# A change to a kernel

A Trainium2 kernel in Tile. Each change is traced through the code before it is run; then its result is given, and at the end why.

## The inputs

From the reference program:

~~~python
D_MODEL = 2048
BATCH = 1
SEQ = 256
DEPTH = 1
GRID_W = 64
HEAD_DIM = 128
N_HEADS = D_MODEL // HEAD_DIM
N_HEADS_NA = N_HEADS // 4
N_HEADS_DIL = N_HEADS - N_HEADS_NA
W_NA = N_HEADS_NA * HEAD_DIM
W_DIL = N_HEADS_DIL * HEAD_DIM
NA_ROWS = 8
NA_COLS = 16
NA_QCOLS = 16
NA_KCOLS = NA_QCOLS + NA_COLS
DIL_PAIRS = ((128, 1), (512, 4), (2048, 16))
D_FF = 5632
PLE_DIM = 256
ROPE_THETA = 10000.0
EPS = 1e-6
NEG = -1e30
kernel_name = "hymba_style_na_dilated_macaron_encoder"
_drawn_inputs = setup_inputs
def setup_inputs(seed: int = 0) -> dict:
    key = jax.random.key(seed)
    ks = jax.random.split(key, 24)
    D = D_MODEL
    f32 = jnp.float32
    def nrm(k, shape, scale):
        return jax.random.normal(k, shape, f32) * scale
    def gain(k):
        return 1.0 + 0.05 * jax.random.normal(k, (DEPTH, D), f32)
    return {
        "x": nrm(ks[0], (BATCH, SEQ, D), 1.0),
        "p": nrm(ks[1], (DEPTH, BATCH, SEQ, PLE_DIM), 1.0),
        "ffn1_pre_g": gain(ks[2]),
        "ffn1_w_gate": nrm(ks[3], (DEPTH, D, D_FF), D ** -0.5),
        "ffn1_w_up": nrm(ks[4], (DEPTH, D, D_FF), D ** -0.5),
        "ffn1_w_down": nrm(ks[5], (DEPTH, D_FF, D), D_FF ** -0.5),
        "ffn1_post_g": gain(ks[6]),
        "mix_pre_g": gain(ks[7]),
        "w_qkv": nrm(ks[8], (DEPTH, D, 3 * D), D ** -0.5),
        "na_rpb": nrm(ks[9], (DEPTH, N_HEADS_NA, 2 * NA_ROWS - 1, 2 * NA_COLS - 1), 0.1),
        "out_g": gain(ks[10]),
        "w_o": nrm(ks[11], (DEPTH, D, D), D ** -0.5),
        "mix_post_g": gain(ks[12]),
        "ffn2_pre_g": gain(ks[13]),
        "ffn2_w_gate": nrm(ks[14], (DEPTH, D, D_FF), D ** -0.5),
        "ffn2_w_up": nrm(ks[15], (DEPTH, D, D_FF), D ** -0.5),
        "ffn2_w_down": nrm(ks[16], (DEPTH, D_FF, D), D_FF ** -0.5),
        "ffn2_post_g": gain(ks[17]),
        "ple_pre_g": gain(ks[18]),
        "w_ple_gate": nrm(ks[19], (DEPTH, D, D), D ** -0.5),
        "w_ple_proj": nrm(ks[20], (DEPTH, PLE_DIM, D), PLE_DIM ** -0.5),
        "ple_post_g": gain(ks[21]),
    }
def setup_inputs(seed=0):
    import zlib
    import numpy as np
    out = dict(_drawn_inputs(seed))
    spreads = {}
    factors = {'ffn2_pre_g': 2.84, 'ffn2_post_g': 4.12, 'ple_pre_g': 18.896, 'ple_post_g': 3.03}
    for name, (base, spread) in spreads.items():
        noise = np.random.default_rng([zlib.crc32(name.encode()), seed]).standard_normal(out[name].shape)
        drawn = base * np.exp(spread * noise) if base else spread * noise
        out[name] = __import__('jax').numpy.asarray(drawn.astype(out[name].dtype))
    for name, factor in factors.items():
        out[name] = (out[name] * factor).astype(out[name].dtype)
    return out
~~~

## The kernel

This version passes the check below.

~~~python
from contextlib import ExitStack
import concourse.bass as bass
import concourse.tile as tile
from concourse import mybir
from concourse.masks import make_identity
from concourse._compat import with_exitstack
F32 = mybir.dt.float32
F32R = mybir.dt.float32r
AF = mybir.ActivationFunctionType
ALU = mybir.AluOpType
AX = mybir.AxisListType
PSUM = bass.MemoryType.PSUM
P = 128
D = 2048
S = 256
NT = S // P
DFF = 5632
PLE = 256
HD = 128
GW = 64
NB = 512
KB = NB // P
EPS = 1e-6
FF_GROUPS = (4, 4, 3)
SUPER = 8
MID = 3
BIG = 3.0e38
@with_exitstack
def encoder_layer(ctx: ExitStack, tc: tile.TileContext, a: dict, out: bass.AP):
    nc = tc.nc
    const = ctx.enter_context(tc.tile_pool(name="const", bufs=1))
    resid = ctx.enter_context(tc.tile_pool(name="resid", bufs=1))
    acts = ctx.enter_context(tc.tile_pool(name="acts", bufs=1))
    wpool = ctx.enter_context(tc.tile_pool(name="wpool", bufs=3))
    gpool = ctx.enter_context(tc.tile_pool(name="gpool", bufs=3))
    work = ctx.enter_context(tc.tile_pool(name="work", bufs=2))
    small = ctx.enter_context(tc.tile_pool(name="small", bufs=4))
    ps_acc = ctx.enter_context(tc.tile_pool(name="ps_acc", bufs=4, space=PSUM))
    ps_tr = ctx.enter_context(tc.tile_pool(name="ps_tr", bufs=2, space=PSUM))
    ps_o = ctx.enter_context(tc.tile_pool(name="ps_o", bufs=2, space=PSUM))
    ident = const.tile([P, P], F32, name="ident")
    make_identity(nc, ident)
    mhalf = const.tile([P, 16], F32, name="mhalf")
    nc.gpsimd.memset(mhalf, -0.5)
    def load_pairs(w, r0, nk, c0, g):
        pairs = []
        for k0 in range(0, nk, 4):
            n = min(4, nk - k0)
            raw = wpool.tile([P, 4, NB], F32, name="raw", bufs=3)
            rows_ = w[r0 + k0 * P : r0 + (k0 + n) * P, c0 : c0 + NB]
            raw_loads.append(nc.sync.dma_start(raw[:, :n], rows_.rearrange("(k p) n -> p k n", p=P)))
            for j in range(0, n, 2):
                wh = wpool.tile([P, 2, NB], F32R, name="wh", bufs=7)
                wl = wpool.tile([P, 2, NB], F32R, name="wl", bufs=7)
                if g is None:
                    nc.scalar.copy(wh, raw[:, j : j + 2])
                    nc.vector.tensor_tensor(wl, raw[:, j : j + 2], wh.bitcast(F32), op=ALU.subtract)
                else:
                    for i in range(min(2, n - j)):
                        k = r0 // P + k0 + j + i
                        nc.scalar.activation(wh[:, i], raw[:, j + i], AF.Copy, scale=g[:, k : k + 1])
                        nc.vector.scalar_tensor_tensor(
                            wl[:, i], raw[:, j + i], g[:, k : k + 1], wh[:, i].bitcast(F32),
                            op0=ALU.mult, op1=ALU.subtract,
                        )
                pairs.append((wh, wl))
        return pairs
    later, raw_loads = [], []
    def product(
        acc, lhs, w, r0, c0, g=None, first=True, last=True, steps=None, ahead=None, mid=None, jobs=True
    ):
        nk = len(lhs)
        s0 = 0
        for n in steps or [nk % SUPER] * (nk % SUPER > 0) + [SUPER] * (nk // SUPER):
            if ahead is not None:
                ahead(s0)
            pairs = load_pairs(w, r0 + s0 * P, n, c0, g)
            for t in range(NT):
                tok = slice(t * P, (t + 1) * P)
                for k in range(n):
                    if mid is not None and t == NT - 1 and s0 + n == nk and k == n - MID:
                        mid()
                    wh, wl = pairs[k // 2]
                    xh, xl = lhs[s0 + k]
                    lead = first and s0 + k == 0
                    tail = last and s0 + k == nk - 1
                    nc.tensor.matmul(acc[t], xh[:, tok], wh[:, k % 2], start=lead, stop=False)
                    nc.tensor.matmul(acc[t], xl[:, tok], wh[:, k % 2], start=False, stop=False)
                    nc.tensor.matmul(acc[t], xh[:, tok], wl[:, k % 2], start=False, stop=tail)
            s0 += n
            if jobs:
                for job in later:
                    job()
                later.clear()
    def accs(name):
        return [ps_acc.tile([P, NB], F32, name=f"{name}{t}", tag="acc") for t in range(NT)]
    def gain(g, c0, name):
        t = gpool.tile([P, NB], F32, name=name, tag="gain")
        nc.sync.dma_start(t, bass.AP(tensor=g.tensor, offset=g.offset + c0, ap=[[0, P], [1, NB]]))
        return t
    def rsqrt_mean(v, n, scale):
        m = small.tile([P, 1], F32, name="m")
        r = small.tile([P, 1], F32, name="r", bufs=30)
        c = scale * scale
        nc.vector.tensor_reduce(m, v, axis=AX.X, op=ALU.add)
        nc.gpsimd.tensor_scalar(m, m, c / n, c * EPS, op0=ALU.mult, op1=ALU.add)
        nc.gpsimd.tensor_tensor(r, m, mhalf[:, :1], op=ALU.pow)
        return r
    def squares(x, acc_col):
        sq = work.tile([P, NB], F32, name="sq", tag="sq")
        nc.scalar.activation(sq, x, AF.Square, accum_out=acc_col)
    def transposed_split(x, hi, lo, t):
        tr = ps_tr.tile([P, KB, P], F32, name="tr", tag="tr")
        for k in range(KB):
            nc.tensor.transpose(tr[:, k], x[:, k * P : (k + 1) * P], ident)
        tok = slice(t * P, (t + 1) * P)
        nc.scalar.copy(hi[:, :, tok], tr)
        nc.vector.tensor_tensor(lo[:, :, tok], tr, hi[:, :, tok].bitcast(F32), op=ALU.subtract)
    def new_split(pool, name, bufs):
        hi = pool.tile([P, KB, S], F32R, name=f"{name}_h", tag=f"{name}_h", bufs=bufs)
        lo = pool.tile([P, KB, S], F32R, name=f"{name}_l", tag=f"{name}_l", bufs=bufs)
        return hi, lo
    def rows(blocks):
        return [(hi[:, k], lo[:, k]) for hi, lo in blocks for k in range(KB)]
    h = resid.tile([P, NT, D], F32, name="h")
    row_g = const.tile([P, 5, D // P], F32, name="row_g")
    nc.sync.dma_start(row_g, a["row_gT"].rearrange("p (i k) -> p i k", i=5))
    xT = a["xT"].rearrange("(k p) s -> p k s", p=P)
    x_blocks = [new_split(acts, "u", D // NB) for _ in range(D // NB)]
    def load_x(k):
        if k % 2:
            return
        hi, lo = (u[:, k % KB : k % KB + 2] for u in x_blocks[k // KB])
        xb = work.tile([P, 2, S], F32, name="xb", tag="hg")
        nc.sync.dma_start(xb, xT[:, k : k + 2])
        nc.scalar.copy(hi, xb)
        nc.vector.tensor_tensor(lo, xb, hi.bitcast(F32), op=ALU.subtract)
    def load_h(k):
        t = k // KB - NT
        if t < 0:
            return
        with tc.issue_after(raw_loads[-1].ins):
            nc.sync.dma_start(h[:, t], a["x"][t * P : (t + 1) * P])
    def prenorm_factor(t):
        ss = small.tile([P, D // NB], F32, name="ssh")
        for b in range(D // NB):
            squares(h[:, t, b * NB : (b + 1) * NB], ss[:, b : b + 1])
        return rsqrt_mean(ss, D, 1.0)
    def residual(fg, ssf, scale, blocks, rs):
        blocks += [new_split(acts, "u", D // NB) for _ in range(D // NB)]
        r = []
        for b0 in range(0, D // NB, 2):
            for t in range(NT):
                if b0 == 0:
                    r.append(rsqrt_mean(ssf[t], D, scale))
                for b in range(b0, b0 + 2):
                    cols = slice(b * NB, (b + 1) * NB)
                    nc.vector.scalar_tensor_tensor(
                        h[:, t, cols], fg[:, t, cols], r[t], h[:, t, cols], op0=ALU.mult, op1=ALU.add
                    )
                    transposed_split(h[:, t, cols], *blocks[b], t)
                yield
        later.append(lambda: rs.extend(prenorm_factor(t) for t in range(NT)))
    def square_sums():
        return [small.tile([P, D // NB], F32, name="ssf") for _ in range(NT)]
    def swiglu(pool, f, ssf, res, blocks, rs, g_pre, w_gate, w_up, w_down, g_post):
        lhs = rows(blocks)
        f0 = 0
        for gi, ng in enumerate(FF_GROUPS):
            hid = []
            for nb in range(f0, f0 + ng):
                gate, up = accs("gate"), accs("up")
                gs = []
                def gate_out():
                    for t in range(NT):
                        s = pool.tile([P, NB], F32, name="sig")
                        nc.scalar.activation(s, gate[t], AF.Sigmoid, scale=rs[t])
                        y = pool.tile([P, NB], F32, name="gs", bufs=3)
                        nc.vector.scalar_tensor_tensor(
                            y, gate[t], rs[t], s, op0=ALU.mult, op1=ALU.mult
                        )
                        gs.append(y)
                if rs is None:
                    steps = [1, 1] + [2] * 7
                    product(gate, lhs, w_gate, 0, nb * NB, g=g_pre, steps=steps, ahead=load_x)
                    product(up, lhs, w_up, 0, nb * NB, g=g_pre, steps=[4] * 4, ahead=load_h)
                    rs = [prenorm_factor(t) for t in range(NT)]
                    gate_out()
                else:
                    product(gate, lhs, w_gate, 0, nb * NB, g=g_pre)
                    gate_out()
                    product(up, lhs, w_up, 0, nb * NB, g=g_pre)
                split = new_split(pool, "hid", 4)
                for t in range(NT):
                    y = pool.tile([P, NB], F32, name="hm")
                    nc.vector.scalar_tensor_tensor(y, up[t], rs[t], gs[t], op0=ALU.mult, op1=ALU.mult)
                    later.append(lambda y=y, split=split, t=t: transposed_split(y, *split, t))
                hid.append(split)
            last = gi == len(FF_GROUPS) - 1
            hrows = rows(hid)
            for b in range(D // NB):
                gp = gain(g_post, b * NB, "g_post") if last else None
                acc = accs("down")
                def down_out(t):
                    f_t = f[:, t, b * NB : (b + 1) * NB]
                    if gi == 0:
                        nc.scalar.copy(f_t, acc[t])
                    else:
                        nc.vector.tensor_tensor(f_t, f_t, acc[t], op=ALU.add)
                    if last:
                        squares(f_t, ssf[t][:, b : b + 1])
                        nc.vector.tensor_tensor(f_t, f_t, gp, op=ALU.mult)
                def mid():
                    down_out(0)
                    if last and b == D // NB - 1:
                        next(res)
                product(acc, hrows, w_down, f0 * NB, b * NB, mid=mid)
                down_out(1)
            f0 += ng
    with tc.tile_pool(name="ffn1", bufs=2) as pool:
        f = pool.tile([P, NT, D], F32, name="f", bufs=1)
        ssf, u_blocks, u_rs = square_sums(), [], []
        res = residual(f, ssf, 2.0, u_blocks, u_rs)
        swiglu(
            pool, f, ssf, res, x_blocks, None, row_g[:, 0],
            a["ffn1_w_gate"], a["ffn1_w_up"], a["ffn1_w_down"], a["ffn1_post_g"],
        )
        list(res)
    rs = u_rs
    mix = ctx.enter_context(ExitStack())
    pool = mix.enter_context(tc.tile_pool(name="mix", bufs=1))
    with ExitStack() as att:
        mconst = att.enter_context(tc.tile_pool(name="mconst", bufs=1))
        attn = att.enter_context(tc.tile_pool(name="attn", bufs=1))
        dil_bias = mconst.tile([P, NT, S], F32, name="dil_bias")
        nc.sync.dma_start(dil_bias, a["dil_bias"].rearrange("(t p) k -> p t k", p=P))
        na_mask = attn.tile([P, NT, S], F32, name="na_mask", tag="y", bufs=2)
        nc.sync.dma_start(na_mask, a["na_mask"].rearrange("(t p) k -> p t k", p=P))
        na_bias = [
            pool.tile([P, KB, S], F32, name="na_bias", tag=f"hid_{x}", bufs=4) for x in "hl"
        ]
        for t in range(NT):
            nc.sync.dma_start(na_bias[t], a["na_bias"][t * P : (t + 1) * P].rearrange("p (h k) -> p h k", h=KB))
            mask = na_mask[:, t].unsqueeze(1).broadcast_to([P, KB, S])
            nc.vector.tensor_tensor(na_bias[t], na_bias[t], mask, op=ALU.add)
        rope = mconst.tile([P, NT, 2, HD], F32, name="rope")
        nc.sync.dma_start(rope, a["rope"].rearrange("(t p) c d -> p t c d", p=P))
        lhs = rows(u_blocks)
        rq = []
        def query_factor():
            for t in range(NT):
                r = small.tile([P, 1], F32, name="rq", bufs=2)
                nc.vector.tensor_scalar(r, rs[t], HD**-0.5, 0.0, op0=ALU.mult, op1=ALU.add)
                rq.append(r)
        later.append(query_factor)
        def heads_transposed(acc, fac, rotate, name):
            hi, lo = (attn.tile([P, KB, S], F32R, name=f"{name}_{x}") for x in "hl")
            def turn(y, t):
                tr = ps_tr.tile([P, KB, P], F32, name="tr", tag="tr")
                for k in range(KB):
                    nc.tensor.transpose(tr[:, k], y[:, k].rearrange("p a d -> p (a d)"), ident)
                tok = slice(t * P, (t + 1) * P)
                nc.scalar.copy(hi[:, :, tok], tr)
                nc.vector.tensor_tensor(lo[:, :, tok], tr, hi[:, :, tok].bitcast(F32), op=ALU.subtract)
            for t in range(NT):
                y = attn.tile([P, KB, 2, HD // 2], F32, name="y", tag="y", bufs=2)
                src = acc[t].rearrange("p (h a d) -> p h a d", a=2, d=HD // 2)
                if rotate:
                    z = work.tile([P, KB, 2, HD // 2], F32, name="z", tag="sq")
                    cos = rope[:, t, 0].unsqueeze(1).broadcast_to([P, KB, HD])
                    nsin = rope[:, t, 1, : HD // 2].unsqueeze(1).broadcast_to([P, KB, HD // 2])
                    sin = rope[:, t, 1, HD // 2 :].unsqueeze(1).broadcast_to([P, KB, HD // 2])
                    nc.vector.scalar_tensor_tensor(
                        y.rearrange("p h a d -> p h (a d)"), acc[t].rearrange("p (h d) -> p h d", d=HD),
                        fac[t], cos, op0=ALU.mult, op1=ALU.mult,
                    )
                    nc.vector.scalar_tensor_tensor(
                        z[:, :, 0], src[:, :, 1], fac[t], nsin, op0=ALU.mult, op1=ALU.mult
                    )
                    nc.vector.scalar_tensor_tensor(
                        z[:, :, 1], src[:, :, 0], fac[t], sin, op0=ALU.mult, op1=ALU.mult
                    )
                    nc.vector.tensor_tensor(y, y, z, op=ALU.add)
                else:
                    nc.scalar.activation(y, src, AF.Copy, scale=fac[t])
                later.append(lambda y=y, t=t: turn(y, t))
            return hi, lo
        def attend(qT, kT, v, bias, o_split):
            for t in range(NT):
                tok = slice(t * P, (t + 1) * P)
                o = ps_o.tile([P, KB, HD], F32, name="o")
                den = small.tile([P, KB], F32, name="den")
                for h0 in range(0, KB, 2):
                    sc = ps_tr.tile([P, 2, S], F32, name="sc", tag="tr")
                    pr = attn.tile([P, 2, S], F32, name="pr", bufs=2)
                    for j in range(2):
                        hh = h0 + j
                        for i, (x, y) in enumerate(((0, 0), (1, 0), (0, 1))):
                            nc.tensor.matmul(
                                sc[:, j], qT[x][:, hh, tok], kT[y][:, hh], start=i == 0, stop=i == 2
                            )
                    for j in range(2):
                        hh = h0 + j
                        sb = attn.tile([P, S], F32, name="sb", bufs=2)
                        nmax = small.tile([P, 1], F32, name="nmax")
                        nc.vector.tensor_tensor_reduce(
                            sb, sc[:, j], bias(t, hh), -1.0, BIG,
                            op0=ALU.add, op1=ALU.min, accum_out=nmax,
                        )
                        nc.scalar.activation(
                            pr[:, j], sb, AF.Exp, bias=nmax, scale=-1.0, accum_out=den[:, hh : hh + 1]
                        )
                    pt = ps_tr.tile([P, 2, NT, P], F32, name="pt", tag="tr")
                    for j in range(2):
                        for kt in range(NT):
                            nc.tensor.transpose(pt[:, j, kt], pr[:, j, kt * P : (kt + 1) * P], ident)
                    pts = attn.tile([P, 2, NT, P], F32, name="pts", bufs=2)
                    nc.scalar.copy(pts, pt)
                    for j in range(2):
                        hh = h0 + j
                        for kt in range(NT):
                            nc.tensor.matmul(
                                o[:, hh], pts[:, j, kt], v[:, kt, hh * HD : (hh + 1) * HD],
                                start=kt == 0, stop=kt == NT - 1,
                            )
                sq = work.tile([P, KB, HD], F32, name="sq", tag="sq")
                nc.scalar.activation(sq, o, AF.Square)
                ss = small.tile([P, KB], F32, name="sso")
                nc.vector.tensor_reduce(ss, sq, axis=AX.X, op=ALU.add)
                d2 = small.tile([P, KB], F32, name="d2")
                nc.vector.scalar_tensor_tensor(d2, den, HD * EPS, den, op0=ALU.mult, op1=ALU.mult)
                nc.vector.tensor_tensor(ss, ss, d2, op=ALU.add)
                nc.vector.tensor_scalar(ss, ss, 1.0 / HD, 0.0, op0=ALU.mult, op1=ALU.add)
                ro = small.tile([P, KB], F32, name="ro")
                nc.gpsimd.tensor_tensor(ro, ss, mhalf[:, :KB], op=ALU.pow)
                on = work.tile([P, KB, HD], F32, name="on", tag="hg")
                nc.vector.tensor_tensor(
                    on, o, ro.unsqueeze(2).broadcast_to([P, KB, HD]), op=ALU.mult
                )
                on = on.rearrange("p h d -> p (h d)")
                later.append(lambda on=on, t=t: transposed_split(on, *o_split, t))
        w_na, w_dil = 4 * HD, 12 * HD
        o_blocks = []
        for g in range(4):
            if g == 0:
                c = (0, w_na, 2 * w_na)
            else:
                c = tuple(3 * w_na + i * w_dil + (g - 1) * NB for i in range(3))
            acc = accs("q")
            product(acc, lhs, a["w_qkv"], 0, c[0], g=row_g[:, 1])
            qT = heads_transposed(acc, rq, g > 0, "qT")
            acc = accs("k")
            product(acc, lhs, a["w_qkv"], 0, c[1], g=row_g[:, 1])
            kT = heads_transposed(acc, rs, g > 0, "kT")
            acc = accs("v")
            product(acc, lhs, a["w_qkv"], 0, c[2], g=row_g[:, 1])
            v = attn.tile([P, NT, NB], F32, name="v")
            for t in range(NT):
                nc.scalar.activation(v[:, t], acc[t], AF.Copy, scale=rs[t])
            o_split = new_split(pool, "hid", 4)
            if g == 0:
                bias = lambda t, hh: na_bias[t][:, hh]
            else:
                bias = lambda t, hh: dil_bias[:, t]
            attend(qT, kT, v, bias, o_split)
            o_blocks.append(o_split)
    lhs = rows(o_blocks)
    pool2 = mix.enter_context(tc.tile_pool(name="mix_f", bufs=1))
    f = pool2.tile([P, NT, D], F32, name="f")
    ssf, u_blocks, rs = square_sums(), [], []
    res = residual(f, ssf, 1.0, u_blocks, rs)
    early = 12
    def mix_out(b, acc, t, gp):
        squares(acc[t], ssf[t][:, b : b + 1])
        nc.vector.tensor_tensor(f[:, t, b * NB : (b + 1) * NB], acc[t], gp, op=ALU.mult)
    started = []
    for b in range(2):
        acc = accs("mo")
        product(acc, lhs[:early], a["w_o"], 0, b * NB, g=row_g[:, 4], last=False, jobs=b > 0)
        started.append(acc)
    for b in range(D // NB):
        gp = gain(a["mix_post_g"], b * NB, "g_post")
        acc = started[b] if b < 2 else accs("mo")
        def mid():
            mix_out(b, acc, 0, gp)
            if b == D // NB - 1:
                next(res)
        k0 = early if b < 2 else 0
        product(acc, lhs[k0:], a["w_o"], k0 * P, b * NB, g=row_g[:, 4], first=k0 == 0, mid=mid)
        mix_out(b, acc, 1, gp)
    list(res)
    mix.close()
    ffn2 = ctx.enter_context(ExitStack())
    f_pool = ffn2.enter_context(tc.tile_pool(name="f2", bufs=1, side="right"))
    p_h = work.tile([P, PLE // P, S], F32R, name="p_h", tag="hg")
    p_l = work.tile([P, PLE // P, S], F32R, name="p_l", tag="hg")
    with tc.tile_pool(name="ffn2", bufs=2) as pool:
        pT = pool.tile([P, PLE // P, S], F32, name="pT", tag="hm")
        nc.sync.dma_start(pT, a["pT"].rearrange("(k p) s -> p k s", p=P))
        nc.scalar.copy(p_h, pT)
        nc.vector.tensor_tensor(p_l, pT, p_h.bitcast(F32), op=ALU.subtract)
        f = f_pool.tile([P, NT, D], F32, name="f")
        ssf, ple_blocks, ple_rs = square_sums(), [], []
        res = residual(f, ssf, 2.0, ple_blocks, ple_rs)
        swiglu(
            pool, f, ssf, res, u_blocks, rs, row_g[:, 2],
            a["ffn2_w_gate"], a["ffn2_w_up"], a["ffn2_w_down"], a["ffn2_post_g"],
        )
    pool = ctx.enter_context(tc.tile_pool(name="ple", bufs=1))
    p_rows = [(p_h[:, k], p_l[:, k]) for k in range(PLE // P)]
    pp = []
    for b in range(D // NB):
        acc = accs("pp")
        product(acc, p_rows, a["w_ple_proj"], 0, b * NB)
        for t in range(NT):
            y = pool.tile([P, NB], F32, name="pp", bufs=NT * D // NB)
            nc.scalar.copy(y, acc[t])
            pp.append(y)
    list(res)
    ffn2.close()
    rs = ple_rs
    lhs = rows(ple_blocks)
    z = pool.tile([P, NT, D], F32, name="z")
    ssz = square_sums()
    for b in range(D // NB):
        cols = slice(b * NB, (b + 1) * NB)
        gp = gain(a["ple_post_g"], b * NB, "g_post")
        acc = accs("pg")
        product(acc, lhs, a["w_ple_gate"], 0, b * NB, g=row_g[:, 3])
        for t in range(NT):
            s = pool.tile([P, NB], F32, name="sig", bufs=2)
            nc.scalar.activation(s, acc[t], AF.Sigmoid, scale=rs[t])
            nc.vector.tensor_tensor(s, s, pp[b * NT + t], op=ALU.mult)
            squares(s, ssz[t][:, b : b + 1])
            nc.vector.tensor_tensor(z[:, t, cols], s, gp, op=ALU.mult)
    for t in range(NT):
        r = rsqrt_mean(ssz[t], D, 1.0)
        for b in range(D // NB):
            cols = slice(b * NB, (b + 1) * NB)
            nc.vector.scalar_tensor_tensor(
                z[:, t, cols], z[:, t, cols], r, h[:, t, cols], op0=ALU.mult, op1=ALU.add
            )
            nc.sync.dma_start(out[t * P : (t + 1) * P, cols], z[:, t, cols])
def _shape_constants():
    import numpy as np
    inv = np.float32(10000.0) ** (-np.arange(0, HD, 2, dtype=np.float32) / np.float32(HD))
    ang = np.arange(S, dtype=np.float32)[:, None] * inv.astype(np.float32)[None, :]
    cos, sin = np.cos(ang).astype(np.float32), np.sin(ang).astype(np.float32)
    rope = np.stack([cos, cos, -sin, sin], axis=1).reshape(S, 2, HD)
    i, j = np.arange(S)[:, None], np.arange(S)[None, :]
    count = np.zeros((S, S), np.int64)
    for window, dil in ((128, 1), (512, 4), (2048, 16)):
        reach = window // (2 * dil)
        count += ((i - j) % dil == 0) & (np.abs(i // dil - j // dil) <= reach)
    dil_bias = np.where(count > 0, np.log(np.maximum(count, 1)), -1e30).astype(np.float32)
    qc, kc = np.arange(S)[:, None] % GW, np.arange(S)[None, :] % GW
    q0 = np.clip(qc - 8, 0, GW - 16)
    na_mask = np.where((kc >= q0) & (kc < q0 + 16), 0.0, -1e30).astype(np.float32)
    return {"rope": rope, "dil_bias": dil_bias, "na_mask": na_mask}
def _bias_rows(rpb):
    import numpy as np
    i, j = np.arange(S)[:, None], np.arange(S)[None, :]
    dr = j // GW - i // GW + 7
    dc = np.clip(j % GW - i % GW + 15, 0, 30)
    return rpb[:, dr, dc].transpose(1, 0, 2).reshape(S, -1)
_WEIGHTS = [
    "ffn1_w_gate", "ffn1_w_up", "ffn1_w_down", "w_qkv", "w_o",
    "ffn2_w_gate", "ffn2_w_up", "ffn2_w_down", "w_ple_gate", "w_ple_proj",
]
_ROW_GAINS = ["ffn1_pre_g", "mix_pre_g", "ffn2_pre_g", "ple_pre_g", "out_g"]
_GAINS = ["ffn1_post_g", "mix_post_g", "ffn2_post_g", "ple_post_g"]
def kernel(**inputs):
    import numpy as np
    import concourse.bacc as bacc
    from concourse.bass_utils import run_bass_kernel_spmd
    x = np.asarray(inputs["x"])[0]
    arrays = {
        "x": x,
        "xT": x.T,
        "pT": np.asarray(inputs["p"])[0, 0].T,
        "row_gT": np.concatenate(
            [np.asarray(inputs[n])[0].reshape(D // P, P).T for n in _ROW_GAINS], axis=1
        ),
        "na_bias": _bias_rows(np.asarray(inputs["na_rpb"])[0]),
    }
    for name in _WEIGHTS + _GAINS:
        arrays[name] = np.asarray(inputs[name])[0]
    arrays.update(_shape_constants())
    arrays = {k: np.ascontiguousarray(v) for k, v in arrays.items()}
    nc = bacc.Bacc("TRN2", target_bir_lowering=False, num_devices=1, dynamic_dma_scratch_size=2048)
    aps = {
        k: nc.dram_tensor(f"in_{k}", v.shape, mybir.dt.from_np(v.dtype), kind="ExternalInput").ap()
        for k, v in arrays.items()
    }
    out = nc.dram_tensor("out", (S, D), F32, kind="ExternalOutput").ap()
    with tile.TileContext(nc) as tc:
        encoder_layer(tc, aps, out)
    r = run_bass_kernel_spmd(nc, [{f"in_{k}": v for k, v in arrays.items()}], core_ids=[0])
    return r.results[0]["out"].reshape(1, S, D)
~~~

## The check

Each version is built for the chip and then run in the instruction-level simulator with its race detector on. The run must end, and the outputs must be finite and agree with the reference within bounds. A version can fail by a data race, a semaphore race, a deadlock, NaN or inf, wrong values, a read of memory that it has not written, or a refusal by the build. The simulator fills memory that was never written with NaN and refuses most reads of bytes that still belong to an earlier tile. Tile gives a tile its slot at its first write; tiles of one tag take their slots in the order in which the code first writes them, while other ready work may be reordered; a deadlock over slots is found when the kernel is built.

## Change 1, to the kernel above

~~~diff
--- before.py
+++ after.py
@@ -21,7 +21,7 @@
 NB = 512
 KB = NB // P
 EPS = 1e-6
-FF_GROUPS = (4, 4, 3)
+FF_GROUPS = (3, 3, 3, 2)
 SUPER = 8
 MID = 3
 BIG = 3.0e38
@@ -32,66 +32,128 @@
     resid = ctx.enter_context(tc.tile_pool(name="resid", bufs=1))
     acts = ctx.enter_context(tc.tile_pool(name="acts", bufs=1))
     wpool = ctx.enter_context(tc.tile_pool(name="wpool", bufs=3))
-    gpool = ctx.enter_context(tc.tile_pool(name="gpool", bufs=3))
+    gpool = ctx.enter_context(tc.tile_pool(name="gpool", bufs=1))
     work = ctx.enter_context(tc.tile_pool(name="work", bufs=2))
     small = ctx.enter_context(tc.tile_pool(name="small", bufs=4))
-    ps_acc = ctx.enter_context(tc.tile_pool(name="ps_acc", bufs=4, space=PSUM))
+    ps_acc = ctx.enter_context(tc.tile_pool(name="ps_acc", bufs=6, space=PSUM))
     ps_tr = ctx.enter_context(tc.tile_pool(name="ps_tr", bufs=2, space=PSUM))
-    ps_o = ctx.enter_context(tc.tile_pool(name="ps_o", bufs=2, space=PSUM))
     ident = const.tile([P, P], F32, name="ident")
     make_identity(nc, ident)
     mhalf = const.tile([P, 16], F32, name="mhalf")
     nc.gpsimd.memset(mhalf, -0.5)
-    def load_pairs(w, r0, nk, c0, g):
-        pairs = []
+    def load_rows(w, r0, n, c0, pool=wpool, bufs=3):
+        raw = pool.tile([P, 4, NB], F32, name="raw", bufs=bufs)
+        rows_ = w[r0 : r0 + n * P, c0 : c0 + NB]
+        raw_loads.append(nc.sync.dma_start(raw[:, :n], rows_.rearrange("(k p) n -> p k n", p=P)))
+        return raw
+    def split(raw):
+        n = raw.shape[1]
+        wh = wpool.tile([P, 2, NB], F32R, name="wh", bufs=6)
+        wl = wpool.tile([P, 2, NB], F32R, name="wl", bufs=6)
+        nc.scalar.copy(wh[:, :n], raw)
+        nc.vector.tensor_tensor(wl[:, :n], raw, wh[:, :n].bitcast(F32), op=ALU.subtract)
+        return [(wh[:, i], wl[:, i]) for i in range(n)]
+    def load_parts(w, r0, nk, c0):
+        parts = []
         for k0 in range(0, nk, 4):
             n = min(4, nk - k0)
-            raw = wpool.tile([P, 4, NB], F32, name="raw", bufs=3)
-            rows_ = w[r0 + k0 * P : r0 + (k0 + n) * P, c0 : c0 + NB]
-            raw_loads.append(nc.sync.dma_start(raw[:, :n], rows_.rearrange("(k p) n -> p k n", p=P)))
+            raw = load_rows(w, r0 + k0 * P, n, c0)
             for j in range(0, n, 2):
-                wh = wpool.tile([P, 2, NB], F32R, name="wh", bufs=7)
-                wl = wpool.tile([P, 2, NB], F32R, name="wl", bufs=7)
-                if g is None:
-                    nc.scalar.copy(wh, raw[:, j : j + 2])
-                    nc.vector.tensor_tensor(wl, raw[:, j : j + 2], wh.bitcast(F32), op=ALU.subtract)
-                else:
-                    for i in range(min(2, n - j)):
-                        k = r0 // P + k0 + j + i
-                        nc.scalar.activation(wh[:, i], raw[:, j + i], AF.Copy, scale=g[:, k : k + 1])
-                        nc.vector.scalar_tensor_tensor(
-                            wl[:, i], raw[:, j + i], g[:, k : k + 1], wh[:, i].bitcast(F32),
-                            op0=ALU.mult, op1=ALU.subtract,
-                        )
-                pairs.append((wh, wl))
-        return pairs
-    later, raw_loads = [], []
+                parts += split(raw[:, j : min(j + 2, n)])
+        return parts
+    def mac(acc, xs, parts, first=False, last=False):
+        for i, ((xh, xl), (wh, wl)) in enumerate(zip(xs, parts)):
+            lead, tail = first and i == 0, last and i == len(parts) - 1
+            nc.tensor.matmul(acc, xh, wh, start=lead, stop=False)
+            nc.tensor.matmul(acc, xl, wh, start=False, stop=False)
+            nc.tensor.matmul(acc, xh, wl, start=False, stop=tail)
+    def of_tile(lhs, t):
+        tok = slice(t * P, (t + 1) * P)
+        return [(hi[:, tok], lo[:, tok]) for hi, lo in lhs]
+    later, raw_loads, ffn_pool = [], [], [None]
     def product(
-        acc, lhs, w, r0, c0, g=None, first=True, last=True, steps=None, ahead=None, mid=None, jobs=True
+        acc, lhs, w, r0, c0, first=True, last=True, steps=None, ahead=None, mid=None, jobs=True
     ):
         nk = len(lhs)
         s0 = 0
         for n in steps or [nk % SUPER] * (nk % SUPER > 0) + [SUPER] * (nk // SUPER):
             if ahead is not None:
                 ahead(s0)
-            pairs = load_pairs(w, r0 + s0 * P, n, c0, g)
+            parts = load_parts(w, r0 + s0 * P, n, c0)
             for t in range(NT):
-                tok = slice(t * P, (t + 1) * P)
-                for k in range(n):
-                    if mid is not None and t == NT - 1 and s0 + n == nk and k == n - MID:
-                        mid()
-                    wh, wl = pairs[k // 2]
-                    xh, xl = lhs[s0 + k]
-                    lead = first and s0 + k == 0
-                    tail = last and s0 + k == nk - 1
-                    nc.tensor.matmul(acc[t], xh[:, tok], wh[:, k % 2], start=lead, stop=False)
-                    nc.tensor.matmul(acc[t], xl[:, tok], wh[:, k % 2], start=False, stop=False)
-                    nc.tensor.matmul(acc[t], xh[:, tok], wl[:, k % 2], start=False, stop=tail)
+                xs = of_tile(lhs[s0 : s0 + n], t)
+                lead, tail = first and s0 == 0, last and s0 + n == nk
+                cut = n - MID if mid is not None and t == NT - 1 and s0 + n == nk else 0
+                if cut > 0:
+                    mac(acc[t], xs[:cut], parts[:cut], first=lead)
+                    lead = False
+                if mid is not None and t == NT - 1 and s0 + n == nk:
+                    mid()
+                cut = max(cut, 0)
+                mac(acc[t], xs[cut:], parts[cut:], first=lead, last=tail)
             s0 += n
             if jobs:
-                for job in later:
-                    job()
-                later.clear()
+                run_later()
+    def run_later():
+        for job in later:
+            job()
+        later.clear()
+    def pair_product(lhs, sums, wa, ca, wb, cb):
+        a11, a12 = of_tile(lhs[:2], 0), of_tile(lhs[2:4], 0)
+        a22 = of_tile(lhs[2:4], 1)
+        s1, s2, s3, s4 = sums
+        nk = len(lhs)
+        def bank(x):
+            return ps_acc.tile([P, NB], F32, name=f"pair_{x}", tag="acc")
+        def part(name):
+            return ffn_pool[0].tile([P, NB], F32, name=name, tag="part", bufs=6)
+        def add(out_, x, y):
+            nc.vector.tensor_tensor(out_, x, y, op=ALU.add)
+        def rest(w, k, c, accs_, first=False, last=False):
+            parts = load_parts(w, k * P, 4, c)
+            for t, acc in accs_:
+                mac(acc, of_tile(lhs[k : k + 4], t), parts, first=first, last=last)
+        ra = load_rows(wa, 0, 4, ca, pool=ffn_pool[0], bufs=2)
+        rb = load_rows(wb, 0, 4, cb, pool=ffn_pool[0], bufs=2)
+        x = bank("x")
+        mac(x, a11, split(ra[:, :2]), first=True, last=True)
+        p1 = part("p1")
+        nc.scalar.copy(p1, x)
+        add(ra[:, :2], ra[:, :2], rb[:, :2])
+        x = bank("x")
+        mac(x, s1, split(ra[:, :2]), first=True, last=True)
+        r5 = part("r5")
+        nc.scalar.copy(r5, x)
+        v, z = bank("v"), bank("z")
+        rest(wb, 4, cb, [(1, v), (0, z)], first=True)
+        run_later()
+        add(ra[:, :2], ra[:, :2], rb[:, 2:])
+        x = bank("x")
+        mac(x, s2, split(ra[:, :2]), first=True, last=True)
+        w_ = part("w")
+        add(w_, x, p1)
+        mac(z, s4, split(rb[:, 2:]))
+        add(rb[:, 2:], rb[:, :2], rb[:, 2:])
+        rest(wb, 8, cb, [(1, v), (0, z)])
+        x = bank("x")
+        mac(x, s3, split(rb[:, 2:]), first=True, last=True)
+        v_ = part("v")
+        add(v_, x, w_)
+        nc.vector.tensor_tensor(w_, r5, w_, op=ALU.subtract)
+        nc.vector.tensor_tensor(r5, r5, v_, op=ALU.subtract)
+        y, x = bank("y"), bank("x")
+        mac(y, a12, split(ra[:, 2:]), first=True)
+        add(ra[:, :2], ra[:, :2], ra[:, 2:])
+        rest(wb, 12, cb, [(1, v), (0, z)], last=True)
+        add(r5, v, r5)
+        add(w_, z, w_)
+        mac(x, a22, split(ra[:, :2]), first=True)
+        for k in (4, 8, 12):
+            rest(wa, k, ca, [(0, y), (1, x)], last=k == 12)
+        assert nk == 16
+        add(p1, y, p1)
+        add(v_, x, v_)
+        return (p1, v_), (w_, r5)
     def accs(name):
         return [ps_acc.tile([P, NB], F32, name=f"{name}{t}", tag="acc") for t in range(NT)]
     def gain(g, c0, name):
@@ -109,13 +171,33 @@
     def squares(x, acc_col):
         sq = work.tile([P, NB], F32, name="sq", tag="sq")
         nc.scalar.activation(sq, x, AF.Square, accum_out=acc_col)
-    def transposed_split(x, hi, lo, t):
+    def transposed_split(x, hi, lo, t, g=None, tag="sq"):
         tr = ps_tr.tile([P, KB, P], F32, name="tr", tag="tr")
         for k in range(KB):
             nc.tensor.transpose(tr[:, k], x[:, k * P : (k + 1) * P], ident)
         tok = slice(t * P, (t + 1) * P)
+        if g is not None:
+            y = work.tile([P, KB, P], F32, name="y_g", tag=tag)
+            nc.vector.tensor_tensor(y, tr, g.unsqueeze(2).broadcast_to([P, KB, P]), op=ALU.mult)
+            tr = y
         nc.scalar.copy(hi[:, :, tok], tr)
         nc.vector.tensor_tensor(lo[:, :, tok], tr, hi[:, :, tok].bitcast(F32), op=ALU.subtract)
+        return tr
+    def token_sums(a11, a12, a21, a22):
+        hi, lo = (
+            acts.tile([P, 2, 2, 2, P], F32R, name=f"sums_{x}", tag=f"sums_{x}") for x in "hl"
+        )
+        y = [work.tile([P, 2, 2, P], F32, name="y_s", tag="sq") for _ in range(2)]
+        nc.vector.tensor_tensor(y[0][:, 0], a21, a22, op=ALU.subtract)
+        nc.vector.tensor_tensor(y[0][:, 1], y[0][:, 0], a11, op=ALU.subtract)
+        nc.vector.tensor_tensor(y[1][:, 0], a11, a21, op=ALU.subtract)
+        nc.vector.tensor_tensor(y[1][:, 1], a12, y[0][:, 1], op=ALU.add)
+        for i in range(2):
+            nc.scalar.copy(hi[:, i], y[i])
+            nc.vector.tensor_tensor(lo[:, i], y[i], hi[:, i].bitcast(F32), op=ALU.subtract)
+        return [
+            [(hi[:, i, j, k], lo[:, i, j, k]) for k in range(2)] for i in range(2) for j in range(2)
+        ]
     def new_split(pool, name, bufs):
         hi = pool.tile([P, KB, S], F32R, name=f"{name}_h", tag=f"{name}_h", bufs=bufs)
         lo = pool.tile([P, KB, S], F32R, name=f"{name}_l", tag=f"{name}_l", bufs=bufs)
@@ -127,14 +209,20 @@
     nc.sync.dma_start(row_g, a["row_gT"].rearrange("p (i k) -> p i k", i=5))
     xT = a["xT"].rearrange("(k p) s -> p k s", p=P)
     x_blocks = [new_split(acts, "u", D // NB) for _ in range(D // NB)]
+    x_first = []
     def load_x(k):
         if k % 2:
             return
         hi, lo = (u[:, k % KB : k % KB + 2] for u in x_blocks[k // KB])
         xb = work.tile([P, 2, S], F32, name="xb", tag="hg")
         nc.sync.dma_start(xb, xT[:, k : k + 2])
-        nc.scalar.copy(hi, xb)
-        nc.vector.tensor_tensor(lo, xb, hi.bitcast(F32), op=ALU.subtract)
+        xg = work.tile([P, 2, S], F32, name="xg", tag="y0" if k < KB else "sq")
+        g = row_g[:, 0, k : k + 2]
+        nc.vector.tensor_tensor(xg, xb, g.unsqueeze(2).broadcast_to([P, 2, S]), op=ALU.mult)
+        nc.scalar.copy(hi, xg)
+        nc.vector.tensor_tensor(lo, xg, hi.bitcast(F32), op=ALU.subtract)
+        if k < KB:
+            x_first.append(xg)
     def load_h(k):
         t = k // KB - NT
         if t < 0:
@@ -146,9 +234,9 @@
         for b in range(D // NB):
             squares(h[:, t, b * NB : (b + 1) * NB], ss[:, b : b + 1])
         return rsqrt_mean(ss, D, 1.0)
-    def residual(fg, ssf, scale, blocks, rs):
+    def residual(fg, ssf, scale, blocks, rs, g, sums=None):
         blocks += [new_split(acts, "u", D // NB) for _ in range(D // NB)]
-        r = []
+        r, y0 = [], []
         for b0 in range(0, D // NB, 2):
             for t in range(NT):
                 if b0 == 0:
@@ -158,44 +246,56 @@
                     nc.vector.scalar_tensor_tensor(
                         h[:, t, cols], fg[:, t, cols], r[t], h[:, t, cols], op0=ALU.mult, op1=ALU.add
                     )
-                    transposed_split(h[:, t, cols], *blocks[b], t)
+                    y = transposed_split(
+                        h[:, t, cols], *blocks[b], t, g[:, b * KB : (b + 1) * KB],
+                        tag="y0" if b == 0 else "sq",
+                    )
+                    if b == 0:
+                        y0.append(y)
                 yield
+        if sums is not None:
+            later.append(lambda: sums.extend(token_sums(*(y[:, i : i + 2] for y in y0 for i in (0, 2)))))
         later.append(lambda: rs.extend(prenorm_factor(t) for t in range(NT)))
     def square_sums():
         return [small.tile([P, D // NB], F32, name="ssf") for _ in range(NT)]
-    def swiglu(pool, f, ssf, res, blocks, rs, g_pre, w_gate, w_up, w_down, g_post):
+    def swiglu(pool, f, ssf, res, blocks, rs, sums, w_gate, w_up, w_down, g_post):
         lhs = rows(blocks)
+        ffn_pool[0] = pool
         f0 = 0
+        def gated(x, t):
+            s = pool.tile([P, NB], F32, name="sig", bufs=1)
+            nc.scalar.activation(s, x, AF.Sigmoid, scale=rs[t])
+            y = pool.tile([P, NB], F32, name="gs", bufs=3)
+            nc.vector.scalar_tensor_tensor(y, x, rs[t], s, op0=ALU.mult, op1=ALU.mult)
+            return y
         for gi, ng in enumerate(FF_GROUPS):
             hid = []
             for nb in range(f0, f0 + ng):
-                gate, up = accs("gate"), accs("up")
-                gs = []
-                def gate_out():
-                    for t in range(NT):
-                        s = pool.tile([P, NB], F32, name="sig")
-                        nc.scalar.activation(s, gate[t], AF.Sigmoid, scale=rs[t])
-                        y = pool.tile([P, NB], F32, name="gs", bufs=3)
-                        nc.vector.scalar_tensor_tensor(
-                            y, gate[t], rs[t], s, op0=ALU.mult, op1=ALU.mult
-                        )
-                        gs.append(y)
-                if rs is None:
-                    steps = [1, 1] + [2] * 7
-                    product(gate, lhs, w_gate, 0, nb * NB, g=g_pre, steps=steps, ahead=load_x)
-                    product(up, lhs, w_up, 0, nb * NB, g=g_pre, steps=[4] * 4, ahead=load_h)
-                    rs = [prenorm_factor(t) for t in range(NT)]
-                    gate_out()
+                c0 = nb * NB
+                if nb > 0:
+                    gate, up = pair_product(lhs, sums, w_gate, c0, w_up, c0)
+                    gs = [gated(gate[t], t) for t in range(NT)]
                 else:
-                    product(gate, lhs, w_gate, 0, nb * NB, g=g_pre)
-                    gate_out()
-                    product(up, lhs, w_up, 0, nb * NB, g=g_pre)
-                split = new_split(pool, "hid", 4)
+                    gate, up = accs("gate"), accs("up")
+                    if rs is None:
+                        steps = [1, 1] + [2] * 7
+                        product(gate, lhs, w_gate, 0, c0, steps=steps, ahead=load_x)
+                        a1, a2 = x_first
+                        half = [slice(t * P, (t + 1) * P) for t in range(NT)]
+                        sums += token_sums(*(x[:, :, h_] for h_ in half for x in (a1, a2)))
+                        product(up, lhs, w_up, 0, c0, steps=[4] * 4, ahead=load_h)
+                        rs = [prenorm_factor(t) for t in range(NT)]
+                        gs = [gated(gate[t], t) for t in range(NT)]
+                    else:
+                        product(gate, lhs, w_gate, 0, c0)
+                        gs = [gated(gate[t], t) for t in range(NT)]
+                        product(up, lhs, w_up, 0, c0)
+                split_ = new_split(pool, "hid", 3)
                 for t in range(NT):
                     y = pool.tile([P, NB], F32, name="hm")
                     nc.vector.scalar_tensor_tensor(y, up[t], rs[t], gs[t], op0=ALU.mult, op1=ALU.mult)
-                    later.append(lambda y=y, split=split, t=t: transposed_split(y, *split, t))
-                hid.append(split)
+                    later.append(lambda y=y, s_=split_, t=t: transposed_split(y, *s_, t))
+                hid.append(split_)
             last = gi == len(FF_GROUPS) - 1
             hrows = rows(hid)
             for b in range(D // NB):
@@ -214,15 +314,15 @@
                     down_out(0)
                     if last and b == D // NB - 1:
                         next(res)
-                product(acc, hrows, w_down, f0 * NB, b * NB, mid=mid)
+                product(acc, hrows, w_down, f0 * NB, b * NB, steps=[KB] * ng, mid=mid)
                 down_out(1)
             f0 += ng
     with tc.tile_pool(name="ffn1", bufs=2) as pool:
         f = pool.tile([P, NT, D], F32, name="f", bufs=1)
         ssf, u_blocks, u_rs = square_sums(), [], []
-        res = residual(f, ssf, 2.0, u_blocks, u_rs)
+        res = residual(f, ssf, 2.0, u_blocks, u_rs, row_g[:, 1])
         swiglu(
-            pool, f, ssf, res, x_blocks, None, row_g[:, 0],
+            pool, f, ssf, res, x_blocks, None, [],
             a["ffn1_w_gate"], a["ffn1_w_up"], a["ffn1_w_down"], a["ffn1_post_g"],
         )
         list(res)
@@ -285,10 +385,10 @@
                     nc.scalar.activation(y, src, AF.Copy, scale=fac[t])
                 later.append(lambda y=y, t=t: turn(y, t))
             return hi, lo
-        def attend(qT, kT, v, bias, o_split):
+        def attend(qT, kT, v, bias, o_split, g):
             for t in range(NT):
                 tok = slice(t * P, (t + 1) * P)
-                o = ps_o.tile([P, KB, HD], F32, name="o")
+                o = ps_acc.tile([P, KB, HD], F32, name="o", tag="acc")
                 den = small.tile([P, KB], F32, name="den")
                 for h0 in range(0, KB, 2):
                     sc = ps_tr.tile([P, 2, S], F32, name="sc", tag="tr")
@@ -338,7 +438,7 @@
                     on, o, ro.unsqueeze(2).broadcast_to([P, KB, HD]), op=ALU.mult
                 )
                 on = on.rearrange("p h d -> p (h d)")
-                later.append(lambda on=on, t=t: transposed_split(on, *o_split, t))
+                later.append(lambda on=on, t=t: transposed_split(on, *o_split, t, g))
         w_na, w_dil = 4 * HD, 12 * HD
         o_blocks = []
         for g in range(4):
@@ -347,13 +447,13 @@
             else:
                 c = tuple(3 * w_na + i * w_dil + (g - 1) * NB for i in range(3))
             acc = accs("q")
-            product(acc, lhs, a["w_qkv"], 0, c[0], g=row_g[:, 1])
+            product(acc, lhs, a["w_qkv"], 0, c[0])
             qT = heads_transposed(acc, rq, g > 0, "qT")
             acc = accs("k")
-            product(acc, lhs, a["w_qkv"], 0, c[1], g=row_g[:, 1])
+            product(acc, lhs, a["w_qkv"], 0, c[1])
             kT = heads_transposed(acc, rs, g > 0, "kT")
             acc = accs("v")
-            product(acc, lhs, a["w_qkv"], 0, c[2], g=row_g[:, 1])
+            product(acc, lhs, a["w_qkv"], 0, c[2])
             v = attn.tile([P, NT, NB], F32, name="v")
             for t in range(NT):
                 nc.scalar.activation(v[:, t], acc[t], AF.Copy, scale=rs[t])
@@ -362,13 +462,13 @@
                 bias = lambda t, hh: na_bias[t][:, hh]
             else:
                 bias = lambda t, hh: dil_bias[:, t]
-            attend(qT, kT, v, bias, o_split)
+            attend(qT, kT, v, bias, o_split, row_g[:, 4, g * KB : (g + 1) * KB])
             o_blocks.append(o_split)
     lhs = rows(o_blocks)
     pool2 = mix.enter_context(tc.tile_pool(name="mix_f", bufs=1))
     f = pool2.tile([P, NT, D], F32, name="f")
-    ssf, u_blocks, rs = square_sums(), [], []
-    res = residual(f, ssf, 1.0, u_blocks, rs)
+    ssf, u_blocks, u_sums, rs = square_sums(), [], [], []
+    res = residual(f, ssf, 1.0, u_blocks, rs, row_g[:, 2], u_sums)
     early = 12
     def mix_out(b, acc, t, gp):
         squares(acc[t], ssf[t][:, b : b + 1])
@@ -376,7 +476,7 @@
     started = []
     for b in range(2):
         acc = accs("mo")
-        product(acc, lhs[:early], a["w_o"], 0, b * NB, g=row_g[:, 4], last=False, jobs=b > 0)
+        product(acc, lhs[:early], a["w_o"], 0, b * NB, last=False, jobs=b > 0)
         started.append(acc)
     for b in range(D // NB):
         gp = gain(a["mix_post_g"], b * NB, "g_post")
@@ -386,7 +486,7 @@
             if b == D // NB - 1:
                 next(res)
         k0 = early if b < 2 else 0
-        product(acc, lhs[k0:], a["w_o"], k0 * P, b * NB, g=row_g[:, 4], first=k0 == 0, mid=mid)
+        product(acc, lhs[k0:], a["w_o"], k0 * P, b * NB, first=k0 == 0, mid=mid)
         mix_out(b, acc, 1, gp)
     list(res)
     mix.close()
@@ -401,9 +501,9 @@
         nc.vector.tensor_tensor(p_l, pT, p_h.bitcast(F32), op=ALU.subtract)
         f = f_pool.tile([P, NT, D], F32, name="f")
         ssf, ple_blocks, ple_rs = square_sums(), [], []
-        res = residual(f, ssf, 2.0, ple_blocks, ple_rs)
+        res = residual(f, ssf, 2.0, ple_blocks, ple_rs, row_g[:, 3])
         swiglu(
-            pool, f, ssf, res, u_blocks, rs, row_g[:, 2],
+            pool, f, ssf, res, u_blocks, rs, u_sums,
             a["ffn2_w_gate"], a["ffn2_w_up"], a["ffn2_w_down"], a["ffn2_post_g"],
         )
     pool = ctx.enter_context(tc.tile_pool(name="ple", bufs=1))
@@ -426,7 +526,7 @@
         cols = slice(b * NB, (b + 1) * NB)
         gp = gain(a["ple_post_g"], b * NB, "g_post")
         acc = accs("pg")
-        product(acc, lhs, a["w_ple_gate"], 0, b * NB, g=row_g[:, 3])
+        product(acc, lhs, a["w_ple_gate"], 0, b * NB)
         for t in range(NT):
             s = pool.tile([P, NB], F32, name="sig", bufs=2)
             nc.scalar.activation(s, acc[t], AF.Sigmoid, scale=rs[t])
@@ -487,7 +587,7 @@
         arrays[name] = np.asarray(inputs[name])[0]
     arrays.update(_shape_constants())
     arrays = {k: np.ascontiguousarray(v) for k, v in arrays.items()}
-    nc = bacc.Bacc("TRN2", target_bir_lowering=False, num_devices=1, dynamic_dma_scratch_size=2048)
+    nc = bacc.Bacc("TRN2", target_bir_lowering=False, num_devices=1, dynamic_dma_scratch_size=512)
     aps = {
         k: nc.dram_tensor(f"in_{k}", v.shape, mybir.dt.from_np(v.dtype), kind="ExternalInput").ap()
         for k, v in arrays.items()
~~~

### Trace

1. The diff, in order.
- `FF_GROUPS` becomes (3,3,3,2). `gpool` goes to 1 buf, `ps_acc` to 6 banks, and `ps_o` goes away.
- `load_rows`, `split`, `load_parts`, `mac` and `of_tile` replace `load_pairs`; `wh`/`wl` go from 7 to 6 bufs.
- `product` has its loop rebuilt around `cut`.
- `pair_product` is new: tag `part` (6), a second `raw` (2), banks x, v, z, y.
- `transposed_split` multiplies by a gain; `token_sums` is new (tags `sums_h`, `sums_l`, `sq`).
- `load_x` writes `xg` under `y0`/`sq`; `residual` takes `g` and `sums`.
- `swiglu` uses pairs for nb > 0, `sig` 1 buf, `hid` 3 bufs, down steps `[KB] * ng`.
- `attend` puts `o` in tag `acc`; the calls lose `g=`; the DMA scratch becomes 512.

2. Is the algebra of `pair_product` right? Let B11, B21 be `ra[:, :2]`, `ra[:, 2:]` and B12, B22 the halves of `rb`. `token_sums` gives s1 = a21-a22, s2 = a21-a22-a11, s3 = a11-a21, s4 = a12+s2.
- w = s2(B11+B12+B22) + a11B11 = (a21-a22)(B11+B12+B22) - a11(B12+B22).
- v_ = w + s3(B12+B22) = a21B11 - a22(B11+B12+B22). Adding a22 times the sum of all four gives a21B11 + a22B21, the second gate tile.
- r5 - w + s4B22 = a11B12 + a12B22, the first up tile.
- r5 - v_ = a21B12 + a22B22, the second up tile.
- p1 + a12B21 is the first gate tile.

The return `(p1, v_), (w_, r5)` matches gate and up by token.

3. Are the halves still original when read? `split(rb[:, 2:])` for s4 precedes `add(rb[:, 2:], rb[:, :2], rb[:, 2:])`, and the add that puts B22 into `ra` precedes both. `w_ = r5 - w_` follows the use of old `w_` in `v_`. In-place adds have exact overlap. Tile tracks the WAR from the ScalarE copy to the VectorE add.

4. Token operands. In ffn1, `x_first` holds `xg` for k=0 and k=2; the comprehension yields a11, a12, a21, a22. In ffn2, `y0` holds token tiles 0 and 1 of block 0, and `i in (0, 2)` gives the same order. `hi[:, i, j, k]` returns s1, s2, s3, s4. The ffn2 job is queued when `list(res)` exhausts the generator and runs after the first step of nb=0's gate product, before nb=1 unpacks `sums`. The two `y0` slots have no other writer in between.

5. PSUM starts. v and z start in `rest(wb, 4, ..., first=True)`; s4 adds to z without start; both stop at k=12. y and the last x start at a12 and a22 and stop in `k == 12`. Each has its own bank, so the Trainium skill's PSUM rule that a `first_mm` clears its whole bank's written bits harms no other group. Banks: 6 + 2 = 8, all eight.

6. Can the six `acc` slots deadlock? First writes in a pair: x, x, v, z, x, x, y, x. The seventh, y, needs a slot whose x was drained by `nc.scalar.copy(p1, x)`; the eighth needs that of `r5`. Neither drain depends on y. At nb=0 gate and up take four. In the mix, `started` holds four and `accs("mo")` at b=2 finds others. `o` is one bank per t, drained by `Square` and `on`. No cycle.

7. SBUF slots. `part`: four per pair, six present, all consumed by `gated` and `hm` before the next returns. `y_s`: both slots of `sq`, written in order, with no third `sq` tile between. `gain` with one buf: the next DMA waits on `down_out(1)`, whose weight loads stand earlier on the sync queue. `wh`: at most four per step of 8, six present. `sig` with one buf only serializes.

8. Down product timing. Group (3): steps 4, 4, 4; `later` runs after step 0, and the last `hid` is read at step 2. Group (2): read at step 1. Earlier `hid` tiles were transposed in the following pair's `run_later`. The fourth `hid` reuses slot 0 after all four down products. `cut` = 4-3 = 1 there, 5 for n=8; `first` is false on the second part. For nk=2 with `mid` None, cut is 0 and the whole list runs. `next(res)` in `mid` reads tile 0's `ssf`, complete after `down_out(0)`.

9. Gains. x gets row 0; the residuals get rows 1, 2, 3; attention blocks get `row_g[:, 4, g*KB:(g+1)*KB]`. After the transpose the partition is the feature, so `unsqueeze(2)` broadcasts over tokens correctly. `prenorm_factor` still reads unscaled `h`. The VectorE multiply has one PSUM input.

10. Space, bytes per partition in an ffn phase. const 512+64+320 = 896; `h` 16384; acts 32768+8192 = 40960; wpool 24576+49152 = 73728; gpool 2048; work 3×4096 = 12288. The pool: f 16384, part 12288, raw 16384, sig 2048, gs 6144, hm 4096, hid 24576 = 81920. Subtotal 228224. small: m 16, r 120, ssh 64, ssf 64, rq 8, den 64, nmax 16, sso, d2, ro 192 = 544. Sum 228768; with scratch 512, 229280 against 224 KiB = 229376: 96 bytes left.

11. Does padding break it? With each small tile rounded to 32 bytes, `small` has 64 slots = 2048 and the sum becomes 230784, 1408 over. The passing code at its widest (attention, about 220000) fits either way and settles nothing. The scratch cut to 512 is just the value at which the unpadded sum fits (1024 would not), which leans toward fitting but is not a proof. The attention phase is now about 218500 and the ple phase about 200000, both clear.

12. Forecast: values, ordering, slots and banks all close. The riskiest new access is the in-place reuse of `ra`/`rb`, closed by the order of the `split` and `add` lines. The one open exposure is the 96-byte margin, where a build refusal would come first. A pass is the more likely outcome.

Verdict before the run: it passes the check (chance of passing: 66 in 100).

### Result

The version was refused by the build.

~~~text
ValueError: Not enough space for pool "ffn1" with 80 kb per partition, max_allocated=0 in MemoryType.SB. There was 78.46875 kb per partition left
  Pool allocated at kernel.py:320
  line 597, in kernel: encoder_layer(tc, aps, out)
~~~

## Trying a fix

Step 11 raised this fault with its padded total: `ffn1` needs 80 kb, 81920 bytes, against 78.46875 kb, 80352, so 1568 are missing, 160 beyond its 1408. A repair must free one 2048-byte buffer; `gs` holds only two live tiles, so its third is spare.

~~~diff
--- before.py
+++ after.py
@@ -266,5 +266,5 @@
             s = pool.tile([P, NB], F32, name="sig", bufs=1)
             nc.scalar.activation(s, x, AF.Sigmoid, scale=rs[t])
-            y = pool.tile([P, NB], F32, name="gs", bufs=3)
+            y = pool.tile([P, NB], F32, name="gs", bufs=2)
             nc.vector.scalar_tensor_tensor(y, x, rs[t], s, op0=ALU.mult, op1=ALU.mult)
             return y
~~~

The pool shrinks to 79872 bytes against 80352, leaving 480; `ffn2`, with `f` moved to `f2`, has the same sum. The two `gs` tiles are read by the `hm` products before the next block writes `gs`, and `hm` slots are freed by transposes traced earlier, so no slot cycle appears. The remaining risk is a fault that the build refusal hid, such as a value or slot error in `pair_product`. Chance of passing: 80 in 100.

The patched version passed the check.

The pass confirms that one buffer fewer in `gs` makes the pools fit, and that nothing the refusal hid fails the check; the patched version was not run on a chip. The patch cures the fault by requesting less memory. "must free one 2048-byte buffer" is too strong: any 1568 bytes suffice. It gives up the third `gs` slot; `part`, with four tiles per pair and six slots, was another place to take one from, not tried here.

## Why change 1 failed

The build compares the padded sum, not the sum of tile sizes: each SBUF tile's slot is rounded up to 32 bytes per partition, so the 64 slots of `small` take 2048 bytes instead of 544. The capacity check is the builder's; the sizes come from the code. Before the change the pool `ffn1` held 63488 bytes, without `part` or its own `raw`, and roughly 15 KiB stayed free.

On a chip. The build refuses this version, so no program exists and nothing reaches a chip.

The trace in hindsight. Step 11 went wrong in its weighing. It computed the padded sum, 230784 bytes, and then set it aside because the unpadded sum fits at a scratch value of 512, which "leans toward fitting". The padding of SBUF tiles to 32 bytes per partition is enough for the refusal, and the many [P, 1] and [P, 4] tiles of `small`, 30 of them `r`, are where it bites. The padded count was short by only 160 bytes, which the printed lines do not pin, and the unpadded one by 1664. Those 160 bytes alone also exceed the 96 of step 10.

Step 10's itemised sums recount correctly, and its 81920 for the pool is the message's 80 kb. Its "96 bytes left" is false as a margin, and step 12 carried it into a forecast of a pass although the padded sum already foretold the refusal. Step 12's other expectation, that values, ordering, slots and banks close, agrees with the pass of the patched version.

To carry over. When a change brings the SBUF total within a few KiB of the limit, round every tile's slot up to a multiple of 32 bytes per partition before comparing. A reduced scratch constant is no evidence that the sum fits.
